# A change to a kernel

A Trainium2 kernel in raw Bass. Each change is traced through the code before it is run; then its result is given, and at the end why.

## The inputs

From the reference program:

~~~python
D_MODEL = 1024
BATCH = 1
SEQ = 512
DEPTH = 2
GRID_W = 64
CTX_LEN = 256
EPS = 1e-6
CONV_CH = 512
CONV_WIDTH = 31
N_HEADS = 8
QK_NOPE = 64
QK_ROPE = 32
V_HEAD = 64
Q_LORA = 256
KV_LORA = 128
ROPE_BASE = 10000.0
Q_BLOCK = 128
SC_CH = D_MODEL
SC_WIDTH = 3
N_EXPERTS = 64
TOP_K = 6
N_GROUPS = 8
TOPK_GROUPS = 4
D_EXPERT = 256
D_SHARED = 256
ROUTED_SCALE = 2.5
ROUTE_BLOCK = 128
N_EVEN = (DEPTH + 1) // 2
N_ODD = DEPTH // 2
IN_A = 2 * CONV_CH
IN_EVEN = IN_A + Q_LORA + KV_LORA + QK_ROPE
OUT_EVEN = CONV_CH + N_HEADS * V_HEAD
kernel_name = "hybrid_convmla_shortconv_moe_dit"
_drawn_inputs = setup_inputs
def setup_inputs(seed: int = 0) -> dict:
    key = jax.random.key(seed)
    ks = iter(jax.random.split(key, 40))
    def nrm(shape, scale):
        return jax.random.normal(next(ks), shape, jnp.float32) * scale
    def gain(shape):
        return 1.0 + nrm(shape, 0.05)
    D = D_MODEL
    return {
        "x": nrm((BATCH, SEQ, D), 1.0),
        "c": nrm((BATCH, D), 1.0),
        "ctx": nrm((BATCH, CTX_LEN, D), 1.0),
        "c_ctx": nrm((D,), 1.0),
        "ada_w": nrm((DEPTH, D, 6 * D), 0.5 * D ** -0.5),
        "ada_b": nrm((DEPTH, 6 * D), 0.02),
        "norm_mix_w": gain((DEPTH, D)),
        "norm_ffn_w": gain((DEPTH, D)),
        "ev_w_in": nrm((N_EVEN, D, IN_EVEN), D ** -0.5),
        "ev_conv_w": nrm((N_EVEN, CONV_WIDTH, 1, CONV_CH), CONV_WIDTH ** -0.5),
        "ev_conv_b": nrm((N_EVEN, CONV_CH), 0.02),
        "ev_ln_w": gain((N_EVEN, CONV_CH)),
        "ev_ln_b": nrm((N_EVEN, CONV_CH), 0.02),
        "ev_q_norm_w": gain((N_EVEN, Q_LORA)),
        "ev_kv_norm_w": gain((N_EVEN, KV_LORA)),
        "ev_w_uq": nrm((N_EVEN, Q_LORA, N_HEADS, QK_NOPE + QK_ROPE), Q_LORA ** -0.5),
        "ev_w_ukv": nrm((N_EVEN, KV_LORA, N_HEADS, QK_NOPE + V_HEAD), KV_LORA ** -0.5),
        "ev_w_out": nrm((N_EVEN, OUT_EVEN, D), OUT_EVEN ** -0.5),
        "od_w_in": nrm((N_ODD, D, 3 * SC_CH), D ** -0.5),
        "od_conv_w": nrm((N_ODD, SC_WIDTH, 1, SC_CH), SC_WIDTH ** -0.5),
        "od_w_out": nrm((N_ODD, SC_CH, D), SC_CH ** -0.5),
        "router_w": nrm((DEPTH, D, N_EXPERTS), D ** -0.5),
        "router_bias": nrm((DEPTH, N_EXPERTS), 0.01),
        "exp_w_gate": nrm((DEPTH, N_EXPERTS, D, D_EXPERT), D ** -0.5),
        "exp_w_up": nrm((DEPTH, N_EXPERTS, D, D_EXPERT), D ** -0.5),
        "exp_w_down": nrm((DEPTH, N_EXPERTS, D_EXPERT, D), D_EXPERT ** -0.5),
        "sh_w_gate": nrm((DEPTH, D, D_SHARED), D ** -0.5),
        "sh_w_up": nrm((DEPTH, D, D_SHARED), D ** -0.5),
        "sh_w_down": nrm((DEPTH, D_SHARED, D), D_SHARED ** -0.5),
        "final_norm_w": gain((D,)),
    }
def setup_inputs(seed=0):
    import zlib
    import numpy as np
    out = dict(_drawn_inputs(seed))
    spreads = {}
    factors = {'ev_q_norm_w': 2.899}
    for name, (base, spread) in spreads.items():
        noise = np.random.default_rng([zlib.crc32(name.encode()), seed]).standard_normal(out[name].shape)
        drawn = base * np.exp(spread * noise) if base else spread * noise
        out[name] = __import__('jax').numpy.asarray(drawn.astype(out[name].dtype))
    for name, factor in factors.items():
        out[name] = (out[name] * factor).astype(out[name].dtype)
    return out
~~~

## The kernel

This version passes the check below. Parts that the changes do not touch are left out, as marked.

~~~python
import concourse.bass as bass
from concourse import mybir
from contextlib import ExitStack
import numpy as np
P = 128
D = 1024
N = 512
NCTX = 256
KEYS = NCTX + N
KC = D // P
TT, TC = N // P, NCTX // P
CONV, TAPS = 512, 31
PAD = TAPS // 2
CC = CONV // P
HEADS, NOPE, ROPE, VH = 8, 64, 32, 64
QL, KVL = 256, 128
LAT = QL + KVL + ROPE
EXPERTS, TOPK, GROUPS, TOPG = 64, 6, 8, 4
# ... lines 19 to 29 left out
HB = 512
DEPTH = 2
UNIT = KC // 2 * 2 * DE
# ... lines 33 to 39 stand in the diff
        sem = lambda name: stack.enter_context(nc.semaphore(name))
        both = lambda name: [sem(f"{name}_{b}") for b in range(2)]
        layers = lambda name: [sem(f"{name}_l{l}") for l in range(DEPTH)]
        keep = lambda name, shape, dt=f32: stack.enter_context(nc.sbuf_tensor(name, shape, dt))
        h = keep("h", [P, TT, D])
        ident = keep("ident", [P, P])
        ones = keep("ones", [P, P])
        before = keep("before", [P, P])
        iota_row = keep("iota_row", [P, P])
# ... lines 49 to 58 stand in the diff
        b2b = keep("b2b", [P, D])
        def region():
            return ExitStack()
        rr = region()
        mr = lambda name, shape, dt=f32: rr.enter_context(nc.sbuf_tensor(name, shape, dt))
        score = mr("score", [P, TT, EXPERTS])
        sel = mr("sel", [P, TT, EXPERTS])
# ... lines 66 to 74 left out
        rbias = mr("rbias", [P, EXPERTS])
        nblk = mr("nblk", [P, EXPERTS])
        pend = mr("pend", [P, EXPERTS])
        bst = mr("bst", [P, EXPERTS])
        code = mr("code", [P, TT * TOPK])
        codei = mr("codei", [P, 2, TT * TOPK], i32)
        slotf = mr("slotf", [P, TT * TOPK])
# ... lines 82 to 90 stand in the diff
        rstd = keep("rstd", [P, 24])
        rope = keep("rope", [P, N])
# ... lines 93 to 97 left out
        m0 = lambda name, shape, dt=f32: r0.enter_context(nc.sbuf_tensor(name, shape, dt))
# ... lines 99 to 130 left out
        m0b = lambda name, shape, dt=f32: r0b.enter_context(nc.sbuf_tensor(name, shape, dt))
# ... lines 132 to 148 stand in the diff
        mm = lambda name, shape, dt=f32: rm.enter_context(nc.sbuf_tensor(name, shape, dt))
# ... lines 150 to 153 left out
        mr = lambda name, shape, dt=f32: rr.enter_context(nc.sbuf_tensor(name, shape, dt))
# ... lines 155 to 188 left out
        yl = ry.enter_context(nc.sbuf_tensor("yl", [P, 2, TOPK, D], f32))
# ... lines 190 to 192 left out
        pp = [stack.enter_context(nc.psum_tensor(f"pp{i}", [P, 2 * HB], f32)) for i in range(4)]
        bank = lambda i: pp[i // 2][:, (i % 2) * HB:(i % 2 + 1) * HB]
# ... lines 195 to 201 stand in the diff
        cw_ps = sem("cw_ps"); cw_out = sem("cw_out")
        wlat_in = sem("wlat_in"); wlat_swap = sem("wlat_swap"); wab_in = both("wab_in"); wab_used = sem("wab_used")
        wu_in = sem("wu_in"); wu_swap = sem("wu_swap"); wo_in = sem("wo_in")
        lat_ps = sem("lat_ps"); lat_out = sem("lat_out"); lat_sq = sem("lat_sq"); lat_var = sem("lat_var"); lat_std = sem("lat_std")
        lat_n = sem("lat_n"); latT_ps = sem("latT_ps"); latT_out = sem("latT_out")
# ... lines 207 to 212 left out
        q_ps = sem("q_ps"); qn_out = sem("qn_out"); qr_out = sem("qr_out")
        s_ps = sem("s_ps"); mx = sem("mx"); ex = sem("ex"); pt_ps = sem("pt_ps"); pt_out = sem("pt_out"); pv_ps = sem("pv_ps")
        o_out = sem("o_out"); oT_ps = sem("oT_ps"); oT_out = sem("oT_out")
        y_ps = sem("y_ps"); y_g = sem("y_g"); h_new = sem("h_new")
# ... lines 217 to 223 stand in the diff
        for name in ("w_in0 w_in1 w_in2 w_in3 w_in4 w_in5 x_in0 x_in1 yw0 yw1 ye0 ye1 yp0 yp1 xp0 x_used x_hi x_lo x_id y_id "
                     "gu_h gu s hm hp h_hi ho whg whd w_gu w_d fence").split():
            L[name] = [sem(name)] * DEPTH
        fin_o = sem("fin_o"); stored = sem("stored"); fw_in = sem("fw_in")
# ... lines 228 to 254 left out
        after = lambda b, i: (1, i) if b == 0 else (0, i + 1)
        prior = lambda b, i: (1, i - 1) if b == 0 else (0, i)
        Y3 = [y.rearrange("(t p e) d -> p t e d", p=P, e=8) for y in Y_dram]
        F3 = [f.rearrange("(t p) d -> p t d", p=P) for f in F_dram]
        adaw_d = [a["ada_w"][l].rearrange("(p k) n -> p k n", k=KC) for l in range(DEPTH)]
# ... lines 260 to 289 stand in the diff
                    sp.wait_ge(wab_used, ci - 1)
                for j in range(2):
                    sp.dma_start(wab[:, ci % 2, :, j, :], win_d[:, :, j * CONV + ci * P:j * CONV + (ci + 1) * P]).then_inc(wab_in[ci % 2], 16)
# ... lines 293 to 314 stand in the diff
                sp.dma_start(rw[:, :, :], a["router_w"][l].rearrange("(p k) e -> p k e", k=KC)).then_inc(s["rconst_in"], 16)
                sp.dma_start(rbias[:, :], a["router_bias"][l:l + 1, :].partition_broadcast(P).rearrange("p a d -> p (a d)")).then_inc(s["rconst_in"], 16)
                def half(r, name, j, u, src):
                    sp.dma_start(raw(r)[:, j * (UNIT // 2):(j + 1) * (UNIT // 2)].rearrange("p (k n) -> p k n", n=DE),
                                 src.rearrange("(p k) n -> p k n", k=KC)[:, u * KC // 2:(u + 1) * KC // 2, :]).then_inc(s[f"w_in{r}"], 16)
# ... lines 320 to 363 left out
                for t in range(TT):
                    if t >= 2:
# ... lines 366 to 372 stand in the diff
            sp.dma_start(b2b[:, :], a["final_norm_w"].rearrange("(a n) -> a n", a=1).partition_broadcast(P).rearrange("p a d -> p (a d)")).then_inc(fw_in, 16)
# ... lines 374 to 377 left out
        @block.gpsimd
# ... lines 379 to 396 stand in the diff
                for half in range(2):
# ... lines 398 to 408 left out
            pool.wait_ge(krc_out, 1)
            pool.wait_ge(wu_swap, 4)
            pool.wait_ge(pool_set, 6)
            for b in range(2):
# ... lines 413 to 421 stand in the diff
                last = pool.value_load(last_loop_pair[0:1, 2 * l:2 * l + 1], min_val=10, max_val=MAXP - 2) + 1
# ... lines 423 to 432 left out
                def gather(b, i, behind):
# ... lines 434 to 437 left out
                    def rows(n):
# ... lines 439 to 462 left out
                    gather(b, 0, False)
# ... lines 464 to 469 stand in the diff
            mmul = nc.tensor.matmul
            def split_mm(o, lh, ll, rh, rl, start, stop):
# ... lines 472 to 504 stand in the diff
            for ci in range(SCC):
# ... lines 506 to 512 stand in the diff
                    if n == 0:
                        pe.wait_ge(rn_done, TT + TC)
                    if n >= 2:
                        pe.wait_ge(t_out, n - 1)
# ... lines 517 to 535 left out
            for ci in range(CC):
# ... lines 537 to 539 left out
                for j in range(2):
# ... lines 541 to 546 stand in the diff
                    ins = nc.tensor.transpose(bank(j)[:, t * P:(t + 1) * P], cqs[:, t, j:QL:2], ident[:, :])
# ... lines 548 to 552 left out
            for t in range(TT):
                ins = nc.tensor.transpose(bank(3)[:, t * P:(t + 1) * P], cqs[:, t, QL:], ident[:, :])
# ... lines 555 to 562 stand in the diff
                mmul(bank(4 + t % 2), ckvT[:, t * P:(t + 1) * P], wukv[:, :, NOPE:], start=True, stop=True).then_inc(v_ps, 1)
# ... lines 564 to 568 left out
            for hd in range(HEADS):
                if hd >= 1:
                    pe.wait_ge(pt_out, TT * hd)
# ... lines 572 to 577 stand in the diff
                pe.wait_ge(kn_out, hd + 1)
                pe.wait_ge(qn_out, hd + 1)
                pe.wait_ge(qr_out, hd + 1)
# ... lines 581 to 588 left out
                for t in range(TT):
# ... lines 590 to 601 stand in the diff
                    for j in range(KEYS // P):
# ... lines 603 to 620 left out
            def mix_out(l, left, n_chunks, wv, base):
                for n in range(2 * TT):
                    t, half = n // 2, n % 2
# ... lines 624 to 633 left out
            def experts(l):
# ... lines 635 to 684 left out
                for q in range(TT):
                    ins = mmul(bank(0)[:, 0:EXPERTS], ones[:, :], mask[:, q, :], start=(q == 0), stop=(q == TT - 1))
# ... lines 687 to 693 stand in the diff
                for n in range(TT * TOPK):
                    pe.wait_ge(s["hot"], at(l, "hot", 2 * (n + 1)))
                    mmul(bank(0)[:, 0:COLS], hot_s[:, n % 4, :], hot_b[:, n % 4, :], start=(n == 0), stop=(n == TT * TOPK - 1)).then_inc(s["hot_used"], 1)
# ... lines 697 to 717 left out
                run_blocks(pe, last, step)
# ... lines 719 to 725 stand in the diff
                if k >= 2:
                    pe.wait_ge(t_out, 2 * KC + k - 1)
# ... lines 728 to 741 left out
            wo1v = wo1.rearrange("p b k n -> p (b k n)").rearrange("p (c n) -> p c n", n=D)
# ... lines 743 to 745 left out
        def _(act):
            act.wait_ge(c_in, 32)
            nc.scalar.activation(csil[:, :, :], ccol[:, :, :], ACT.Silu).then_inc(csil_ok, 1)
# ... lines 749 to 775 stand in the diff
                w = QL + KVL if t < TT else KVL
                nc.scalar.activation(cqs[:, t, QL + KVL - w:], bank(2 + t % 2)[:, 0:w], ACT.Copy).then_inc(lat_out, 1)
# ... lines 778 to 787 left out
            for ci in range(CC):
                act.wait_ge(wab_used, ci + 1)
# ... lines 790 to 796 stand in the diff
            act.wait_ge(latT_ps, 4)
            nc.scalar.activation(ckvT[:, 0:NCTX], bank(2)[:, 0:NCTX], ACT.Copy, scale=kvw[:, 0:1]).then_inc(latT_out, 1)
            nc.scalar.activation(ckvT[:, NCTX:], bank(3), ACT.Copy, scale=kvw[:, 0:1]).then_inc(latT_out, 1)
# ... lines 800 to 802 left out
            for hd in range(HEADS):
# ... lines 804 to 807 left out
                for t in range(TT):
# ... lines 809 to 812 left out
                    nc.scalar.activation(pe_[:, n % 2, :], pp[n % 2][:, 0:KEYS], ACT.Exp, bias=stat[:, n % 4, 0:1],
                                         accum_out=stat[:, n % 4, 1:2]).then_inc(ex, 1)
# ... lines 815 to 828 left out
            for ci in range(CC):
                act.wait_ge(dn, ci + 1)
                nc.scalar.activation(catT[:, 0, ci, :], cy[:, ci, :], ACT.Silu, scale=cvw[:, ci, TAPS + 1:TAPS + 2],
                                     bias=cvw[:, ci, TAPS + 2:TAPS + 3]).then_inc(ca_out, 1)
            def experts(l):
                s = {k: v[l] for k, v in L.items()}
                for t in range(TT):
                    act.wait_ge(h_new, 2 * (TT * l + t + 1))
                    nc.scalar.activation(yl[:, 1, 2 + t, :], h[:, t, :], ACT.Square, accum_out=ssq[:, t:t + 1]).then_inc(sq_done, 1)
                act.wait_ge(var_done, 2 + 2 * l)
                nc.scalar.activation(rstd[:, 0:TT], rstd[:, 0:TT], ACT.Sqrt).then_inc(std_done, 1)
                act.wait_ge(s["rconst_in"], at(l, "rconst_in", 32))
                nc.scalar.activation(rwh[:, :, :], rw[:, :, :], ACT.Copy).then_inc(s["rw_hi"], 1)
# ... lines 842 to 904 left out
            for t in range(TT):
                act.wait_ge(L["hfin"][0], TT)
# ... lines 907 to 913 stand in the diff
                if ci >= 2:
                    act.wait_ge(z_out, ci - 1)
                nc.scalar.activation(cgs[:, ci % 2, :], bank(2 + 3 * (ci % 2) + 1), ACT.Copy).then_inc(cg_out, 1)
# ... lines 917 to 923 left out
        def _(dve):
# ... lines 925 to 928 left out
            def link(ins):
# ... lines 930 to 958 stand in the diff
                V.tensor_scalar(rn[:, t, :], h[:, t, :] if t < TT else hc[:, t - TT, :], rstd[:, t:t + 1], None, ALU.mult).then_inc(rn_done, 1)
# ... lines 960 to 966 stand in the diff
            link(V.tensor_scalar(rstd[:, k0:k0 + TT + TC], ssq[:, k0:k0 + TT + TC], 1.0 / KVL, EPS, ALU.mult, ALU.add))
            V.reciprocal(rstd[:, q0:k0 + TT + TC], rstd[:, q0:k0 + TT + TC]).then_inc(lat_var, 1)
# ... lines 969 to 977 left out
            V.tensor_tensor(krT[R0:R1, NCTX:], rt[R0:R1, 0, :], rt[R0:R1, 1, :], ALU.add).then_inc(kr_out, 1)
            dve.wait_ge(pool_set, 6)
# ... lines 980 to 985 stand in the diff
                    link(V.tensor_scalar(cy[:, ci, :], vpad[:, ci, 0:N], cvw[:, ci, 0:1], cvw[:, ci, TAPS:TAPS + 1], ALU.mult, ALU.add))
# ... lines 987 to 995 left out
            for hd in range(HEADS):
# ... lines 997 to 1005 left out
                for t in range(TT):
# ... lines 1007 to 1009 left out
                    for _ in range(4):
# ... lines 1011 to 1016 stand in the diff
                pass
# ... lines 1018 to 1025 left out
            dve.wait_ge(cstd, 1)
            dve.wait_ge(d_done, CC)
# ... lines 1028 to 1034 stand in the diff
                    V.tensor_tensor(tmp[:, n % 2, :], bank(base + n % 2), g1b[:, cols], ALU.mult).then_inc(y_g, 1)
                    dve.wait_ge(y_g, 2 * TT * l + n + 1)
                    V.tensor_tensor(h[:, t, cols], h[:, t, cols], tmp[:, n % 2, :], ALU.add).then_inc(h_new, 1)
            residual(0, rt, 4)
            def bc(ap, shape):
# ... lines 1040 to 1048 stand in the diff
                    V.tensor_tensor(acc[:, t, :], acc[:, t, :], b2b[:, :], ALU.add).then_inc(s["f_done"], 1)
                dve.wait_ge(s["rw_hi"], at(l, "rw_hi", 1))
# ... lines 1051 to 1120 left out
                link(V.tensor_tensor_scan(pend[:, :], ones[:, 0:EXPERTS], nblk[:, :], 0.0, ALU.mult, ALU.add))
                link(V.tensor_scalar(junk_e[:, :], pend[:, :], iota_part[:, 0:1], None, ALU.is_le, ALU.add, accum_out=becol[:, :]))
# ... lines 1123 to 1130 stand in the diff
                link(V.tensor_reduce(code[:, :].rearrange("p (t k) -> p t k", k=TOPK), eqw[:, :, :, :], AX.X, ALU.add))
# ... lines 1132 to 1152 left out
                    V.tensor_scalar(hot_s[:, n % 4, :], iota_row[:, :], slotf[:, n:n + 1], None, ALU.is_equal).then_inc(s["hot"], 1)
                    V.tensor_scalar(hot_b[:, n % 4, :], iota_row[:, 0:COLS], blkf[:, n:n + 1], pair_val[:, t, k:k + 1], ALU.is_equal, ALU.mult).then_inc(s["hot"], 1)
                dve.wait_ge(s["be_ps"], at(l, "be_ps", 1))
                V.tensor_scalar(etab[:, :], bank(1)[0:1, 256:256 + COLS], float(EXPERTS - 1), None, ALU.min).then_inc(s["tables"], 1)
                link(V.tensor_scalar(last_loop_pair[:, 2 * l + 1:2 * l + 2], pend[0:1, EXPERTS - 1:EXPERTS], -3.0, None, ALU.add))
                V.tensor_scalar(last_loop_pair[:, 2 * l:2 * l + 1], last_loop_pair[:, 2 * l + 1:2 * l + 2], 1, None, ALU.logical_shift_right).then_inc(s["tables"], 1)
                dve.wait_ge(s["hot_used"], at(l, "hot_used", TT * TOPK))
                V.tensor_scalar(vtab[:, :], bank(0)[:, 0:COLS], float(EMPTY), None, ALU.add).then_inc(s["tables"], 1)
                dve.wait_ge(s["tables"], at(l, "tables", 3))
                V.tensor_scalar(ttab[:, :], vtab[:, :], 3, None, ALU.logical_shift_right).then_inc(s["tables"], 1)
# ... lines 1163 to 1166 left out
                def rows_lo(b, i):
                    for g in range(2):
                        dve.wait_ge(s["x_hi"], 2 * cn.n(b, i) + g + 1)
                        part = slice(g * KC // 2, (g + 1) * KC // 2)
# ... lines 1171 to 1198 left out
                for t in range(TT):
                    dve.wait_ge(s[f"yl_in{t % 2}"], at(l, f"yl_in{t % 2}", 16 * (t // 2 + 1)))
# ... lines 1201 to 1206 stand in the diff
            stats(0, TT, D, 3 * TT + TC, var_done)
# ... lines 1208 to 1214 stand in the diff
                dve.wait_ge(cg_out, ci + 1)
                dve.wait_ge(u3_ps, 3 * ci + 2)
                V.tensor_tensor(zz[:, b, 1:N + 1], bank(2 + 3 * b + 2), cgs[:, b, :], ALU.mult).then_inc(z_out, 1)
# ... lines 1218 to 1234 left out
def constants():
    half = ROPE // 2
# ... lines 1237 to 1240 left out
    cos, sin = np.cos(ang), np.sin(ang)
# ... lines 1242 to 1251 stand in the diff
    nc = bacc.Bacc("TRN2", target_bir_lowering=False, num_devices=1)
    arrays = {name: np.ascontiguousarray(inputs[name]) for name in NAMES}
# ... lines 1254 to 1261 stand in the diff
~~~

## The check

Each version is built for the chip and then run in the instruction-level simulator with its race detector on. The run must end, and the outputs must be finite and agree with the reference within bounds. A version can fail by a data race, a semaphore race, a deadlock, NaN or inf, wrong values, a read of memory that it has not written, or a refusal by the build. The simulator fills memory that was never written with NaN and refuses most reads of bytes that still belong to an earlier tile.

## Change 1, to the kernel above

~~~diff
--- before.py
+++ after.py
@@ -33,7 +33,7 @@
 def build(nc, a, out, scratch):
     f32, f32r, i32, u32 = mybir.dt.float32, mybir.dt.float32r, mybir.dt.int32, mybir.dt.uint32
     ALU, ACT, AX = mybir.AluOpType, mybir.ActivationFunctionType, mybir.AxisListType
-    F_dram, Y_dram = scratch
+    F_dram, Y_dram, M_dram = scratch
     x, c, ctx_in, c_ctx = a["x"], a["c"], a["ctx"], a["c_ctx"]
     stack = ExitStack()
     with stack:
@@ -49,10 +49,10 @@
         iota_part = keep("iota_part", [P, 1])
         pair_val = keep("pair_val", [P, TT, 8])
         one_over = keep("one_over", [P, P])
-        first_row = keep("first_row", [2, P])
         ccol = keep("ccol", [P, 2, KC])
         csil = keep("csil", [P, 2, KC])
-        acol = keep("acol", [P, 2, KC, 2])
+        acol = keep("acol", [P, 2, 2, KC])
+        nwcol = keep("nwcol", [P, DEPTH, KC])
         g1b = keep("g1b", [P, D])
         g2b = keep("g2b", [P, D])
         a2b = keep("a2b", [P, D])
@@ -82,9 +82,10 @@
         blkf = mr("blkf", [P, TT * TOPK])
         junk_e = mr("junk_e", [P, EXPERTS])
         rr.close()
-        nrow = keep("nrow", [2, D])
-        mrow = keep("mrow", [2, 2, D])
-        adab = keep("adab", [P, 2, HB])
+        nrow = keep("nrow", [P, D])
+        mrow = keep("mrow", [2, 2, HB])
+        adab = keep("adab", [2, 2, HB])
+        rt = keep("rt", [P, 2, HB])
         adaw = keep("adaw", [P, 2, KC, HB])
         last_loop_pair = keep("last_loop_pair", [1, 2 * DEPTH], i32)
         ssq = keep("ssq", [P, 24])
@@ -132,17 +133,17 @@
         catT = m0b("catT", [P, 2, CC, N])
         oo = m0b("oo", [P, TT, HEADS * VH])
         r0b.close()
-        rt = adab
         wo0 = adaw
         r1 = region()
         m1 = lambda name, shape, dt=f32: r1.enter_context(nc.sbuf_tensor(name, shape, dt))
         rn1 = m1("rn1", [P, TT, D])
         aT1 = m1("aT1", [P, KC, N])
-        w3 = m1("w3", [P, 3, KC, 3, P])
         zz = m1("zz", [P, 2, N + 2])
         cgs = m1("cgs", [P, 2, N])
         zt = m1("zt", [P, 2, N])
         oT1 = m1("oT1", [P, SCC, N])
+        gap1 = m1("gap1", [P, D - 4])
+        w3 = m1("w3", [P, 3, KC, 3, P])
         r1.close()
         wo1 = adaw
         rm = region()
@@ -195,7 +196,7 @@
         c_in = sem("c_in"); x_in = sem("x_in"); hc_in = sem("hc_in"); const_in = sem("const_in"); rows_in = sem("rows_in")
         q_const = sem("q_const"); pool_set = sem("pool_set")
         ada_in = both("ada_in"); ada_ps = sem("ada_ps"); ada_row = sem("ada_row")
-        ada_gain = sem("ada_gain"); ada_out_ps = sem("ada_out_ps"); ada_col = sem("ada_col"); ada_out = sem("ada_out"); nrow_in = sem("nrow_in")
+        mod_st = both("mod_st"); acol_in = sem("acol_in"); ada_col = sem("ada_col"); g1_in = sem("g1_in"); ab_in = sem("ab_in"); g2_in = sem("g2_in")
         csil_ok = sem("csil_ok")
         sq_done = sem("sq_done"); var_done = sem("var_done"); std_done = sem("std_done"); rn_done = sem("rn_done")
         t_ps = sem("t_ps"); t_out = sem("t_out")
@@ -217,7 +218,7 @@
         w3_in = [sem(f"w3_in{i}") for i in range(3)]
         u3_ps = sem("u3_ps"); cg_out = sem("cg_out"); z_out = sem("z_out"); o1_out = sem("o1_out")
         PER = {"f_done": TT, "f_stored": 16 * TT, "fT_ps": KC, "fT_out": KC, "lg_ps": 1, "sc_out": 1, "rt": 1,
-               "rk_in": 1, "rk_ps": 1, "hot": 2 * TT * TOPK, "hot_used": TT * TOPK, "tables": 4, "be_ps": 1, "rconst_in": 32,
+               "rk_in": 1, "rk_ps": 1, "places": 1, "hot": 2 * TT * TOPK, "hot_used": TT * TOPK, "tables": 4, "be_ps": 1, "rconst_in": 32,
                "rw_hi": 1, "rw_lo": 1, "fT_hi": KC, "comb": TT * TOPK, "hfin": TT, "yl_in0": 16 * TT // 2, "yl_in1": 16 * TT // 2}
         L = {name: [sem(name)] * DEPTH for name in PER}
         at = lambda l, name, n: PER[name] * l + n
@@ -260,30 +261,24 @@
         win_d = a["ev_w_in"][0].rearrange("(p k) n -> p k n", k=KC)
         w3_d = a["od_w_in"][0].rearrange("(p k) (j n) -> p k j n", k=KC, j=3)
         NSEC = 6
-        LAST_ROW = (1, 4)
+        SH1, SC1, G1, SH2, SC2, G2 = range(NSEC)
+        CHUNKS = 2 * NSEC
+        FIRST = 4
+        MID = 4
         @block.sync
         def _(sp):
             sp.dma_start(ccol[:, 0, :], c.rearrange("a (p k) -> (a p) k", k=KC)).then_inc(c_in, 16)
             sp.dma_start(ccol[:, 1, :], c_ctx.rearrange("(p k) -> p k", k=KC)).then_inc(c_in, 16)
             sp.dma_start(h[:, :, :], x[0].rearrange("(t p) d -> p t d", p=P)).then_inc(x_in, 16)
             sp.dma_start(hc[:, :, :], ctx_in[0].rearrange("(t p) d -> p t d", p=P)).then_inc(hc_in, 16)
-            def load_ada(l):
-                def load_norm(name, which):
-                    if which + 2 * l:
-                        sp.wait_ge(ada_gain, which + 2 * l)
-                    sp.dma_start(nrow[:, :], a[name][l:l + 1, :].partition_broadcast(2).rearrange("p a d -> p (a d)")).then_inc(nrow_in, 16)
-                load_norm("norm_mix_w", 0)
-                for n in range(2 * NSEC):
-                    m = 2 * NSEC * l + n
-                    if m >= 2:
-                        sp.wait_ge(ada_row, m - 1)
-                    if n == 8:
-                        load_norm("norm_ffn_w", 1)
-                    if l and n == 0:
-                        sp.wait_ge(h_new, 2 * TT)
-                    sp.dma_start(adaw[:, m % 2, :, :], adaw_d[l][:, :, n * HB:(n + 1) * HB]).then_inc(ada_in[m % 2], 16)
-                    sp.dma_start(adab[0:2, m % 2, :], a["ada_b"][l:l + 1, n * HB:(n + 1) * HB].partition_broadcast(2).rearrange("p a d -> p (a d)")).then_inc(ada_in[m % 2], 16)
-            load_ada(0)
+            def load_ada(m):
+                l, n = m // CHUNKS, m % CHUNKS
+                if m >= 2:
+                    sp.wait_ge(ada_row, m - 1)
+                sp.dma_start(adaw[:, m % 2, :, :], adaw_d[l][:, :, n * HB:(n + 1) * HB]).then_inc(ada_in[m % 2], 16)
+                sp.dma_start(adab[:, m % 2, :], a["ada_b"][l:l + 1, n * HB:(n + 1) * HB].partition_broadcast(2).rearrange("p a d -> p (a d)")).then_inc(ada_in[m % 2], 16)
+            for m in range(FIRST):
+                load_ada(m)
             sp.dma_start(wlat[:, :, 0:LAT], win_d[:, :, 2 * CONV:]).then_inc(wlat_in, 16)
             for ci in range(CC):
                 if ci >= 2:
@@ -293,22 +288,26 @@
                 if ci == 1:
                     sp.dma_start(wuq[:, :, :, 0:NOPE + ROPE], a["ev_w_uq"][0].rearrange("(p j) h d -> p j h d", j=2)).then_inc(wu_in, 16)
                     sp.dma_start(wukv[:, :, :], a["ev_w_ukv"][0]).then_inc(wu_in, 16)
-            sp.wait_ge(ada_row, 2 * NSEC)
+                    load_ada(FIRST)
+                    load_ada(FIRST + 1)
+            for m in range(FIRST + 2, DEPTH * CHUNKS):
+                load_ada(m)
             wo0v = wo0.rearrange("p b k n -> p (b k n)").rearrange("p (c n) -> p c n", n=D)
+            sp.wait_ge(ada_row, DEPTH * CHUNKS - 1)
             sp.dma_start(wo0v[:, 0:CC, :], a["ev_w_out"][0, 0:CONV, :].rearrange("(c p) n -> p c n", p=P)).then_inc(wo_in, 16)
+            sp.wait_ge(ada_row, DEPTH * CHUNKS)
             sp.dma_start(wo0v[:, CC:2 * CC, :], a["ev_w_out"][0, CONV:, :].rearrange("(p c) n -> p c n", c=CC)).then_inc(wo_in, 16)
+            def load_wo():
+                wo1v = wo1.rearrange("p b k n -> p (b k n)").rearrange("p (c n) -> p c n", n=D)
+                sp.dma_start(wo1v, a["od_w_out"][0].rearrange("(c p) n -> p c n", p=P)).then_inc(wo_in, 16)
             def load_short_conv():
                 for ci in range(SCC):
-                    if ci < 3:
-                        if ci == 0:
-                            sp.wait_ge(L["hfin"][0], TT)
-                    else:
+                    if ci == 3:
+                        load_wo()
+                    if ci >= 3:
                         sp.wait_ge(u3_ps, 3 * (ci - 2))
                     for j in range(3):
                         sp.dma_start(w3[:, ci % 3, :, j, :], w3_d[:, :, j, ci * P:(ci + 1) * P]).then_inc(w3_in[ci % 3], 16)
-                sp.wait_ge(ada_row, 4 * NSEC)
-                wo1v = wo1.rearrange("p b k n -> p (b k n)").rearrange("p (c n) -> p c n", n=D)
-                sp.dma_start(wo1v, a["od_w_out"][0].rearrange("(c p) n -> p c n", p=P)).then_inc(wo_in, 16)
             def experts(l):
                 s = {k: v[l] for k, v in L.items()}
                 sp.wait_ge(h_new, 2 * TT * (l + 1))
@@ -366,7 +365,6 @@
                         sp.wait_ge(s["comb"], at(l, "comb", TOPK * (t - 1)))
                     sp.dma_start(yl[:, t % 2, :, :], Y3[l][:, t, 0:TOPK, :]).then_inc(s[f"yl_in{t % 2}"], 16)
             experts(0)
-            load_ada(1)
             load_short_conv()
             experts(1)
             sp.wait_ge(L["hfin"][1], 2 * TT)
@@ -379,18 +377,38 @@
         def _(pool):
             for dst, name in ((ident, "k_ident"), (before, "k_before"), (rope, "k_rope")):
                 pool.dma_start(dst[:, :], a[name]).then_inc(const_in, 16)
-            pool.dma_start(first_row[:, :], a["k_first"]).then_inc(const_in, 16)
             pool.dma_start(crow[0:TAPS, :], a["ev_conv_w"][0].rearrange("t a n -> t (a n)")).then_inc(rows_in, 16)
             for j, name in enumerate(("ev_conv_b", "ev_ln_w", "ev_ln_b")):
                 pool.dma_start(crow[TAPS + j:TAPS + j + 1, :], a[name]).then_inc(rows_in, 16)
             pool.dma_start(orow[:, :], a["od_conv_w"][0].rearrange("t a n -> t (a n)")).then_inc(rows_in, 16)
             pool.dma_start(qnw[:, :], a["ev_q_norm_w"].rearrange("a (p j) -> p (a j)", j=2)).then_inc(q_const, 16)
             pool.dma_start(kvw[:, :], a["ev_kv_norm_w"].rearrange("a p -> p a")).then_inc(q_const, 16)
+            pool.dma_start(nwcol[:, :, :], a["norm_mix_w"].rearrange("l (p k) -> p l k", k=KC)).then_inc(q_const, 16)
             nc.gpsimd.memset(ones[:, :], 1.0).then_inc(pool_set, 1)
             nc.gpsimd.memset(one_over[:, :], 1.0 / CONV).then_inc(pool_set, 1)
             nc.gpsimd.iota(iota_row[:, :], pattern=[[1, P]], base=0, channel_multiplier=0, allow_small_or_imprecise_dtypes=True).then_inc(pool_set, 1)
             nc.gpsimd.iota(iota_part[:, :], pattern=[[0, 1]], base=0, channel_multiplier=1, allow_small_or_imprecise_dtypes=True).then_inc(pool_set, 1)
             nc.gpsimd.iota(pair_val[:, :, :], pattern=[[8 * P, TT], [1, 8]], base=-EMPTY, channel_multiplier=8, allow_small_or_imprecise_dtypes=True).then_inc(pool_set, 1)
+            def store_rows(m0, m1):
+                for m in range(m0, m1):
+                    pool.wait_ge(ada_row, m + 1)
+                    n = m % CHUNKS
+                    pool.dma_start(M_dram[m // CHUNKS][:, n * HB:(n + 1) * HB], mrow[:, m % 2, :]).then_inc(mod_st[m % 2], 16)
+            def rows_stored(m):
+                for b in range(2):
+                    pool.wait_ge(mod_st[b], 16 * m // 2)
+            def load_columns(l):
+                for sct in (SH1, SC1):
+                    pool.dma_start(acol[:, sct, :, :], M_dram[l][:, sct * D:(sct + 1) * D].rearrange("r (p k) -> p r k", k=KC)).then_inc(acol_in, 16)
+            def load_row(l, sct, dst, signal):
+                pool.dma_start(dst[:, :], M_dram[l][0:1, sct * D:(sct + 1) * D].partition_broadcast(P).rearrange("p a d -> p (a d)")).then_inc(signal, 16)
+            def load_ffn_rows(l):
+                load_row(l, SH2, b2b, ab_in)
+                load_row(l, SC2, a2b, ab_in)
+                pool.dma_start(nrow[:, :], a["norm_ffn_w"][l:l + 1, :].partition_broadcast(P).rearrange("p a d -> p (a d)")).then_inc(ab_in, 16)
+            store_rows(0, FIRST)
+            rows_stored(FIRST)
+            load_columns(0)
             pool.wait_ge(wlat_in, 16)
             q8 = ROPE // 4
             for ax in range(2):
@@ -413,9 +431,20 @@
                 if b:
                     pool.wait_ge(kr_copy, b)
                 nc.gpsimd.tensor_copy(kT[NOPE:NOPE + ROPE, b, :], krT[NOPE:NOPE + ROPE, :]).then_inc(kr_copy, 1)
+            store_rows(FIRST, CHUNKS)
+            rows_stored(CHUNKS)
+            load_row(0, G1, g1b, g1_in)
+            load_ffn_rows(0)
+            load_row(0, G2, g2b, g2_in)
+            store_rows(CHUNKS, DEPTH * CHUNKS)
+            rows_stored(DEPTH * CHUNKS)
+            pool.wait_ge(t_out, 2 * KC)
+            load_columns(1)
             def experts(l):
                 s = {k: v[l] for k, v in L.items()}
                 pool.wait_ge(h_new, 2 * TT * (l + 1))
+                if l + 1 < DEPTH:
+                    load_row(l + 1, G1, g1b, g1_in)
                 pool.wait_ge(kr_copy, 2)
                 pool.wait_ge(s["tables"], at(l, "tables", 4))
                 pool.wait_ge(s["f_stored"], at(l, "f_stored", 16 * TT))
@@ -464,6 +493,9 @@
                 run_blocks(pool, last, step)
                 scatter(1, last, True)
             experts(0)
+            load_ffn_rows(1)
+            pool.wait_ge(L["hfin"][0], TT)
+            load_row(1, G2, g2b, g2_in)
             experts(1)
         @block.tensor
         def _(pe):
@@ -472,33 +504,14 @@
                 mmul(o, lh, rh, start=start, stop=False)
                 mmul(o, lh, rl, start=False, stop=False)
                 return mmul(o, ll, rh, start=False, stop=stop)
-            def ada(l):
-                for sct in range(NSEC):
-                    for half in range(2):
-                        m = 2 * NSEC * l + 2 * sct + half
-                        pe.wait_ge(ada_in[m % 2], 32 * (m // 2 + 1))
-                        if m >= 2:
-                            pe.wait_ge(ada_row, m - 1)
-                        for k in range(KC):
-                            ins = mmul(bank(m % 2)[0:2, :], csil[:, :, k], adaw[:, m % 2, k, :], start=(k == 0), stop=(k == KC - 1))
-                        ins.then_inc(ada_ps, 1)
-                    m = NSEC * l + sct
-                    g = 2 * l + sum(q <= sct for q in LAST_ROW)
-                    pe.wait_ge(ada_gain, g) if sct in LAST_ROW else pe.wait_ge(ada_row, 2 * (m + 1))
-                    if sct < 2:
-                        if l or sct:
-                            pe.wait_ge(ada_col, 2 * l + sct)
-                        for k in range(KC):
-                            ins = mmul(bank(2)[:, 2 * k:2 * k + 2], mrow[:, m % 2, k:D:KC], ident[0:2, 0:2], start=True, stop=True)
-                        ins.then_inc(ada_out_ps, 1)
-                    else:
-                        for half in range(2):
-                            n = 8 * l + 2 * (sct - 2) + half
-                            if n >= 2:
-                                pe.wait_ge(ada_out, n - 1)
-                            ins = mmul(bank(4 + half), first_row[:, :], mrow[:, m % 2, half * HB:(half + 1) * HB], start=True, stop=True)
-                            ins.then_inc(ada_out_ps, 1)
-            pe.wait_ge(const_in, 64)
+            def ada_part(m, k0, k1, o):
+                if k0 == 0:
+                    pe.wait_ge(ada_in[m % 2], 32 * (m // 2 + 1))
+                for k in range(k0, k1):
+                    ins = mmul(o[0:2, :], csil[:, :, k], adaw[:, m % 2, k, :], start=(k == 0), stop=(k == KC - 1))
+                if k1 == KC:
+                    ins.then_inc(ada_ps, 1)
+            pe.wait_ge(const_in, 48)
             pe.wait_ge(rows_in, 80)
             for ci in range(CC):
                 ins = nc.tensor.transpose(bank(6)[:, ci * 40:ci * 40 + TAPS + 3], crow[:, ci * P:(ci + 1) * P], ident[0:TAPS + 3, 0:TAPS + 3])
@@ -506,7 +519,11 @@
                 ins = nc.tensor.transpose(bank(6)[:, 256 + ci * 4:256 + ci * 4 + 3], orow[:, ci * P:(ci + 1) * P], ident[0:3, 0:3])
             ins.then_inc(cw_ps, 1)
             pe.wait_ge(csil_ok, 1)
-            ada(0)
+            for m in range(FIRST):
+                if m >= 2:
+                    pe.wait_ge(ada_row, m - 1)
+                ada_part(m, 0, KC, bank(m % 2))
+            pe.wait_ge(ada_row, FIRST)
             for k in range(KC):
                 for part in range(2):
                     n = 2 * k + part
@@ -541,6 +558,12 @@
                     for k in range(KC):
                         ins = mmul(bank(6 + j), wab[:, ci % 2, k, j, :], aT[:, k, NCTX:], start=(k == 0), stop=(k == KC - 1))
                     ins.then_inc(u_ps if j == 0 else wab_used, 1)
+            pe.wait_ge(kr_out, 1)
+            pe.wait_ge(krc_out, 1)
+            for m in range(FIRST, FIRST + MID):
+                if m >= FIRST + 2:
+                    pe.wait_ge(ada_row, m - 1)
+                ada_part(m, 0, KC, bank(4 + m % 2))
             pe.wait_ge(lat_n, 2 * TT + TC)
             for j in range(2):
                 for t in range(TT):
@@ -555,8 +578,7 @@
             ins.then_inc(latT_ps, 1)
             pe.wait_ge(wu_in, 32)
             pe.wait_ge(latT_out, 4)
-            pe.wait_ge(kr_out, 1)
-            pe.wait_ge(krc_out, 1)
+            pe.wait_ge(ada_row, FIRST + MID)
             for t in range(TT + TC):
                 if t >= 2:
                     pe.wait_ge(vv_out, t - 1)
@@ -572,6 +594,7 @@
                 for n0, nn in ((0, HB), (HB, KEYS - HB)):
                     ins = mmul(pp[3][0:NOPE, n0:n0 + nn], wukv[:, hd, 0:NOPE], ckvT[:, n0:n0 + nn], start=True, stop=True)
                 ins.then_inc(kn_ps, 1)
+                pe.wait_ge(ada_row, FIRST + MID + 2 * hd)
                 for j in range(2):
                     ins = mmul(bank(5), wuq[:, j, hd, :], cqT[:, j, :], start=(j == 0), stop=(j == 1))
                 ins.then_inc(q_ps, 1)
@@ -590,12 +613,17 @@
                     n = hd * TT + t
                     if t + 1 < TT:
                         scores(t + 1)
+                    m, k0 = FIRST + MID + n // 2, n % 2 * KC // 2
+                    if n % 2 == 0:
+                        pe.wait_ge(ada_row, m)
+                    ada_part(m, k0, k0 + KC // 4, bank(5))
                     pe.wait_ge(ex, n + 1)
                     if n >= 1:
                         pe.wait_ge(pt_out, n)
                     for j in range(KEYS // P):
                         ins = nc.tensor.transpose(pp[3][:, j * P:(j + 1) * P], pe_[:, n % 2, j * P:(j + 1) * P], ident[:, :])
                     ins.then_inc(pt_ps, 1)
+                    ada_part(m, k0 + KC // 4, k0 + KC // 2, bank(5))
                     pe.wait_ge(pt_out, n + 1)
                     if n >= 1:
                         pe.wait_ge(o_out, n)
@@ -687,7 +715,7 @@
                 ins.then_inc(s["rk_ps"], 1)
                 tile_down(0)
                 tile_down(1)
-                pe.wait_ge(s["rt"], at(l, "rt", 1))
+                pe.wait_ge(s["places"], at(l, "places", 1))
                 mmul(bank(1)[0:1, 256:256 + COLS], becol[0:COLS, :], ident[0:COLS, 0:COLS], start=True, stop=True).then_inc(s["be_ps"], 1)
                 tile_gu(2)
                 tile_gu(3)
@@ -719,7 +747,6 @@
                 hidden_T(1, cn.block(1, last))
                 down(1, cn.block(1, last), cn.split(1, last, 2))
             experts(0)
-            ada(1)
             for k in range(KC):
                 if k == 0:
                     pe.wait_ge(rn_done, TT + TC + TT)
@@ -749,27 +776,22 @@
             def squares(src, n0, cols):
                 for n, (row, junk) in enumerate(src):
                     nc.scalar.activation(junk, row, ACT.Square, accum_out=ssq[:, n0 + n:n0 + n + 1]).then_inc(sq_done, 1)
-            def ada(l):
-                for n in range(8):
-                    dst = (g1b, b2b, a2b, g2b)[n // 2]
-                    act.wait_ge(ada_out_ps, 10 * l + 2 + n + 1)
-                    nc.scalar.activation(dst[:, (n % 2) * HB:(n % 2 + 1) * HB], bank(4 + n % 2), ACT.Copy).then_inc(ada_out, 1)
             act.wait_ge(x_in, 16)
             act.wait_ge(hc_in, 16)
             squares([(h[:, t, :], rn[:, t, :]) for t in range(TT)] + [(hc[:, t, :], rn[:, TT + t, :]) for t in range(TC)], 0, D)
             act.wait_ge(var_done, 1)
             nc.scalar.activation(rstd[:, 0:TT + TC], rstd[:, 0:TT + TC], ACT.Sqrt).then_inc(std_done, 1)
-            ada(0)
             def modulate_T(k0, ks, parts, dst, n0):
                 for k in range(ks):
                     for part in range(parts):
                         n = n0 + parts * k + part
                         act.wait_ge(t_ps, n + 1)
                         if n == n0:
-                            act.wait_ge(ada_col, 2 * (n0 > 0) + 2)
+                            act.wait_ge(acol_in, 64 if n0 else 32)
+                            act.wait_ge(ada_col, 2 if n0 else 1)
                         o = dst[:, k, NCTX:] if parts == 2 and part == 0 else (dst[:, k, 0:NCTX] if part else dst[:, k, :])
                         nc.scalar.activation(o, bank(n % 2)[:, 0:(NCTX if part else N)], ACT.Identity,
-                                             scale=acol[:, 1, k, part:part + 1], bias=acol[:, 0, k, part:part + 1]).then_inc(t_out, 1)
+                                             scale=acol[:, 1, part, k:k + 1], bias=acol[:, 0, part, k:k + 1]).then_inc(t_out, 1)
             modulate_T(0, KC, 2, aT, 0)
             for t in range(TT + TC):
                 act.wait_ge(lat_ps, t + 1)
@@ -790,7 +812,7 @@
                 if ci >= 2:
                     act.wait_ge(v_out, ci - 1)
                 nc.scalar.activation(csg[:, ci % 2, :], bank(7), ACT.Sigmoid).then_inc(sg_out, 1)
-            act.wait_ge(q_const, 32)
+            act.wait_ge(q_const, 48)
             for j in range(2):
                 act.wait_ge(latT_ps, j + 1)
                 nc.scalar.activation(cqT[:, j, :], bank(j), ACT.Copy, scale=qnw[:, j:j + 1]).then_inc(latT_out, 1)
@@ -907,7 +929,6 @@
                 nc.scalar.activation(rn1[:, t, :], h[:, t, :], ACT.Square, accum_out=ssq[:, t:t + 1]).then_inc(sq_done, 1)
             act.wait_ge(var_done, 3)
             nc.scalar.activation(rstd[:, 0:TT], rstd[:, 0:TT], ACT.Sqrt).then_inc(std_done, 1)
-            ada(1)
             modulate_T(0, KC, 1, aT1, 2 * KC)
             for ci in range(SCC):
                 act.wait_ge(u3_ps, 3 * ci + 1)
@@ -930,29 +951,22 @@
                 mark(ins)
                 dve.wait_ge(chain, steps[0])
             V = nc.vector
-            cum = (1, 2, 4, 6, 8, 10)
             def stats(n0, n1, width, squares, done):
                 if squares:
                     dve.wait_ge(sq_done, squares)
                 link(V.tensor_scalar(rstd[:, n0:n1], ssq[:, n0:n1], 1.0 / width, EPS, ALU.mult, ALU.add))
                 V.reciprocal(rstd[:, n0:n1], rstd[:, n0:n1]).then_inc(done, 1)
-            def ada(l):
-                for sct in range(NSEC):
-                    sg_ = NSEC * l + sct
-                    if sg_ >= 2:
-                        dve.wait_ge(ada_out_ps, 10 * l + cum[sct - 2] if sct >= 2 else 10 * (l - 1) + cum[sct + 4])
-                    for half in range(2):
-                        m = 2 * sg_ + half
-                        dve.wait_ge(ada_ps, m + 1)
-                        V.scalar_tensor_tensor(mrow[:, sg_ % 2, half * HB:(half + 1) * HB], bank(m % 2)[0:2, :], 1.0 if sct in LAST_ROW else 0.0,
-                                               adab[0:2, m % 2, :], ALU.add, ALU.add).then_inc(ada_row, 1)
-                    if sct in LAST_ROW:
-                        dve.wait_ge(ada_row, 2 * sg_ + 2)
-                        dve.wait_ge(nrow_in, 16 * (2 * l + LAST_ROW.index(sct) + 1))
-                        V.tensor_tensor(mrow[:, sg_ % 2, :], mrow[:, sg_ % 2, :], nrow[:, :], ALU.mult).then_inc(ada_gain, 1)
-                    if sct < 2:
-                        dve.wait_ge(ada_out_ps, 10 * l + sct + 1)
-                        V.tensor_copy(acol[:, sct, :, :], bank(2)[:, 0:2 * KC].rearrange("p (k j) -> p k j", j=2)).then_inc(ada_col, 1)
+            def ada_row_of(m, src):
+                dve.wait_ge(ada_ps, m + 1)
+                if m >= 2:
+                    dve.wait_ge(mod_st[m % 2], 16 * (m // 2))
+                V.tensor_tensor(mrow[:, m % 2, :], src[0:2, :], adab[:, m % 2, :], ALU.add).then_inc(ada_row, 1)
+            def column_gains(l):
+                dve.wait_ge(q_const, 48)
+                dve.wait_ge(acol_in, 32 * (l + 1))
+                for r in range(2):
+                    ins = V.scalar_tensor_tensor(acol[:, SC1, r, :], acol[:, SC1, r, :], 1.0, nwcol[:, l, :], ALU.add, ALU.mult)
+                ins.then_inc(ada_col, 1)
             stats(0, TT + TC, D, TT + TC, var_done)
             dve.wait_ge(std_done, 1)
             for t in range(TT + TC):
@@ -960,7 +974,9 @@
             dve.wait_ge(cw_ps, 1)
             V.tensor_copy(cvw[:, :, :], bank(6)[:, 0:CC * 40].rearrange("p (c n) -> p c n", n=40)[:, :, 0:TAPS + 3]).then_inc(cw_out, 1)
             V.tensor_copy(odw[:, :, :], bank(6)[:, 256:256 + SCC * 4].rearrange("p (c n) -> p c n", n=4)[:, :, 0:3]).then_inc(cw_out, 1)
-            ada(0)
+            for m in range(FIRST):
+                ada_row_of(m, bank(m % 2))
+            column_gains(0)
             dve.wait_ge(lat_sq, 2 * TT + TC)
             q0, k0 = 8, 8 + TT
             mark(V.tensor_scalar(rstd[:, q0:k0], ssq[:, q0:k0], 1.0 / QL, EPS, ALU.mult, ALU.add))
@@ -980,6 +996,8 @@
             for ci in range(CC):
                 dve.wait_ge(sg_out, ci + 1)
                 V.tensor_tensor(vpad[:, ci, PAD:PAD + N], bank(6), csg[:, ci % 2, :], ALU.mult).then_inc(v_out, 1)
+            for m in range(FIRST, FIRST + MID):
+                ada_row_of(m, bank(4 + m % 2))
             def conv_steps():
                 for ci in range(CC):
                     dve.wait_ge(v_out, ci + 1)
@@ -1011,6 +1029,8 @@
                         next(conv, None)
                     dve.wait_ge(ex, n + 1)
                     link(V.reciprocal(stat[:, n % 4, 2:3], stat[:, n % 4, 1:2]))
+                    if n % 2:
+                        ada_row_of(FIRST + MID + n // 2, bank(5))
                     dve.wait_ge(pv_ps, n + 1)
                     V.tensor_scalar(oo[:, t, hd * VH:(hd + 1) * VH], bank(4)[:, 0:VH], stat[:, n % 4, 2:3], None, ALU.mult).then_inc(o_out, 1)
             for _ in conv:
@@ -1028,7 +1048,7 @@
             for ci in range(CC):
                 V.tensor_tensor(cy[:, ci, :], cy[:, ci, :], csg[:, 0, :], ALU.mult).then_inc(dn, 1)
             def residual(l, tmp, base):
-                dve.wait_ge(ada_out, 8 * l + 2)
+                dve.wait_ge(g1_in, 16 * (l + 1))
                 for n in range(2 * TT):
                     t, cols = n // 2, slice(n % 2 * HB, (n % 2 + 1) * HB)
                     dve.wait_ge(y_ps, 2 * TT * l + n + 1)
@@ -1040,9 +1060,10 @@
                 return ap.to_broadcast(shape)
             def experts(l):
                 s = {k: v[l] for k, v in L.items()}
+                dve.wait_ge(ab_in, 48 * (l + 1))
+                link(V.scalar_tensor_tensor(a2b[:, :], a2b[:, :], 1.0, nrow[:, :], ALU.add, ALU.mult))
                 stats(0, TT, D, TT + TC + TT + 2 * TT * l, var_done)
                 dve.wait_ge(std_done, 2 + 2 * l)
-                dve.wait_ge(ada_out, 8 * l + 8)
                 dve.wait_ge(h_new, 2 * TT * (l + 1))
                 for t in range(TT):
                     link(V.scalar_tensor_tensor(acc[:, t, :], h[:, t, :], rstd[:, t:t + 1], a2b[:, :], ALU.mult, ALU.mult))
@@ -1123,8 +1144,9 @@
                 V.tensor_tensor(bst[:, :], pend[:, :], nblk[:, :], ALU.subtract).then_inc(s["rt"], 1)
                 dve.wait_ge(s["rt"], at(l, "rt", 1))
                 link(V.tensor_scalar(bst[:, :], bst[:, :], float(P), None, ALU.mult))
-                link(V.tensor_tensor(sel[:, :, :], bank(1)[:, 0:TT * EXPERTS].rearrange("p (t e) -> p t e", e=EXPERTS),
-                                     bc(bst[:, :].unsqueeze(1), [P, TT, EXPERTS]), ALU.add))
+                V.tensor_tensor(sel[:, :, :], bank(1)[:, 0:TT * EXPERTS].rearrange("p (t e) -> p t e", e=EXPERTS),
+                                bc(bst[:, :].unsqueeze(1), [P, TT, EXPERTS]), ALU.add).then_inc(s["places"], 1)
+                dve.wait_ge(s["places"], at(l, "places", 1))
                 for t in range(TT):
                     ins = V.tensor_tensor(eqw[:, t, :, :], eq[:, t, :, :], bc(sel[:, t, :].unsqueeze(1), full[:1] + full[2:]), ALU.mult)
                 link(ins)
@@ -1201,6 +1223,8 @@
                     for k in range(TOPK):
                         V.scalar_tensor_tensor(acc[:, t, :], yl[:, t % 2, k, :], wts[:, t, k:k + 1], acc[:, t, :], ALU.mult, ALU.add).then_inc(s["comb"], 1)
                         dve.wait_ge(s["comb"], at(l, "comb", TOPK * t + k + 1))
+                    if t == 0:
+                        dve.wait_ge(g2_in, 16 * (l + 1))
                     link(V.tensor_tensor(acc[:, t, :], acc[:, t, :], g2b[:, :], ALU.mult))
                     V.tensor_tensor(h[:, t, :], h[:, t, :], acc[:, t, :], ALU.add).then_inc(s["hfin"], 1)
             experts(0)
@@ -1208,7 +1232,7 @@
             dve.wait_ge(std_done, 3)
             for t in range(TT):
                 V.tensor_scalar(rn1[:, t, :], h[:, t, :], rstd[:, t:t + 1], None, ALU.mult).then_inc(rn_done, 1)
-            ada(1)
+            column_gains(1)
             link(V.memset(zz[:, :, :], 0.0))
             for ci in range(SCC):
                 b = ci % 2
@@ -1242,10 +1266,8 @@
     rope = np.zeros((P, N), np.float32)
     rope[NOPE:NOPE + ROPE] = np.stack([cos, cos], 1).reshape(ROPE, N)
     rope[NOPE + ROPE:] = np.stack([-sin, sin], 1).reshape(ROPE, N)
-    first = np.zeros((2, P), np.float32)
-    first[0] = 1.0
     return {"k_ident": np.eye(P, dtype=np.float32), "k_before": np.triu(np.ones((P, P), np.float32), 1),
-            "k_rope": rope, "k_first": first}
+            "k_rope": rope}
 def kernel(**inputs):
     import concourse.bacc as bacc
     from concourse.bass_utils import run_bass_kernel_spmd
@@ -1254,8 +1276,8 @@
     arrays.update(constants())
     aps = {name: nc.dram_tensor(f"in_{name}", v.shape, mybir.dt.from_np(v.dtype), kind="ExternalInput").ap() for name, v in arrays.items()}
     out = nc.dram_tensor("out", (1, N, D), mybir.dt.float32, kind="ExternalOutput").ap()
-    scratch = [[nc.dram_tensor(f"{name}{l}", (rows, D), mybir.dt.float32, kind="Internal").ap() for l in range(DEPTH)]
-               for name, rows in (("rows_for_experts", N), ("rows_of_experts", N * 8))]
+    scratch = [[nc.dram_tensor(f"{name}{l}", shape, mybir.dt.float32, kind="Internal").ap() for l in range(DEPTH)]
+               for name, shape in (("rows_for_experts", (N, D)), ("rows_of_experts", (N * 8, D)), ("modulation", (2, 6 * D)))]
     build(nc, aps, out, scratch)
     result = run_bass_kernel_spmd(nc, [{f"in_{name}": v for name, v in arrays.items()}], core_ids=[0])
     return result.results[0]["out"]
~~~

### Trace

1. Hunks in order.
- Scratch gains `M_dram`.
- `first_row` goes. `acol` becomes [P,2,2,KC] and `nwcol` is added. `nrow` gets 128 partitions, `mrow` and `adab` shrink, and `rt` becomes its own buffer.
- Region `r1` is reordered: `w3` moves last, behind `gap1`.
- Semaphores `mod_st`, `acol_in`, `g1_in`, `ab_in`, `g2_in` and `places` are new; `ada_gain`, `ada_out_ps`, `ada_out` and `nrow_in` go.
- SP loads all 24 ada chunks in layer 0, `w3` loads lose the `hfin` wait, and `wo1` loads at `ci == 3`.
- Pool stores modulation rows to DRAM and reloads them as columns and broadcasts.
- PE runs ada chunks 0-3 on banks 0/1, 4-7 on banks 4/5, and 8-23 on bank 5 inside attention.
- ACT and DVE lose `ada(l)`. DVE gains `ada_row_of` and `column_gains`.
- `sel` signals `places`, and the bank 1 matmul waits for it. `k_first` goes.

2. Space. `nrow` keeps 4096 bytes per partition, `mrow` drops 8192 to 4096, `rt` adds 4096, `first_row` frees 512 and `nwcol` adds 64. The persistent total shrinks by 448 bytes. `r1` gains the 4080 bytes of `gap1` in an overlay whose siblings are not fully printed, so no sum can be formed.

3. Can two increments confuse `mod_st`? The store of m waits `ada_row >= m+1`. DVE writes row m after `mod_st[m % 2] >= 16*(m//2)`. For m=2 that is 16, so store 0 has landed; for m=6 it is 48 and for m=23 it is 176. One store per slot is in flight at a time. `rows_stored(4)` asks 32 of each, `rows_stored(12)` 96 and `rows_stored(24)` 192, all full counts. The DRAM reads therefore follow landed writes, which is the completion rule of the Trainium skill's DMA page.

4. SP slots. `load_ada(m)` waits `ada_row >= m-1`, so row m-2, which shares the slot, is finished. m=2 waits 1, m=12 waits 11, m=23 waits 22. `ada_in[m%2]` reaches 32*(m//2+1) with both DMAs of a chunk. `wo0v[:,0:CC]` is 4096 floats, exactly slot 0. Its last chunk is m=22 and the wait is 23. The second half waits 24. Both close.

5. Start-up cycle? DVE rows 2 and 3 need Pool stores 0 and 1. Before those Pool has only constant DMAs, memsets and iotas. PE m=2 waits `ada_row` 1. `column_gains(0)` waits `acol_in` 32, two DMAs that follow `rows_stored(4)`. ACT waits `ada_col` 1. PE's transposes wait `ada_row >= 4` before reusing banks 0/1. No cycle. `nwcol` is the third `q_const` DMA and both printed waits ask 48. `const_in` now has three DMAs and PE waits 48; other waits on it, if any, are in left-out lines.

6. Middle chunks. PE waits `kr_out` and `krc_out` before banks 4/5. For m=6 it waits `ada_row` 5. DVE m=6 needs `mod_st[0] >= 48`, hence store 4, which Pool issues after the `kr_copy` copies. Those need `krc_out`, `wu_swap`, `pool_set` and key data. SP issues the `wu` loads at ci=1 before its later ada loads, so Pool is not held by chunk 6. PE's `ada_row >= 8` frees banks 4/5 before the values matmuls.

7. Attention chunks. m = 8 + n//2, k0 = 0 or 4. For n=0, parts 0-2 and 2-4 run; for n=1, 4-6 and 6-8 with `ada_ps`. At n=31, m=23. Can bank 5 be disturbed mid-group? Q for head hd waits `ada_row >= 8+2*hd`, and the first part follows `qn_out` and `qr_out`. Between parts, scores use banks 0-3, probability transposes banks 6/7, and pv bank 4. The bank used by the `oT` transposes is left out, so nothing is claimed for it. DVE reads bank 5 at odd n before waiting on `pv_ps`, and PE's m=9 start waits `ada_row` 9, which came at n=1. No cycle there: `ada_ps` precedes PE's wait for `pt_out`.

8. Is the shared `chain` or in-place work unsafe? `column_gains` writes two disjoint rows in place, both operands SBUF starting at partition 0. The second carries the increment, and the PSUM page calls the VectorE queue strict FIFO. `a2b` is linked before use. `mrow` output and inputs use partitions 0-1, with one PSUM source. Legal.

9. Broadcast rewrites. `load_columns(1)` waits `t_out` 16, after every layer 0 modulate read. `g1b` for layer 1 loads after `h_new` 8, past all `V.tensor_tensor(tmp..., g1b)`. `load_ffn_rows(1)` follows Pool's `experts(0)`, which waited for `f_stored`, after all `a2b`/`b2b` use. `g2b` waits `hfin` 4. Counts: `g1_in` 16/32, `ab_in` 48/96, `g2_in` 16/32; each second batch is issued after DVE passed the first wait.

10. `places`: one increment per layer. PE writes bank 1 after DVE has read its ranks. The wait also covers `becol`, linked earlier. The matmul that follows feeds `etab`; no cycle, since DVE waits `be_ps` later.

11. `w3` without `hfin`. Bytes in `r1`, summing sizes alone: rn1 0-16384, aT1 to 32768, zz to 36880, cgs to 40976, zt to 45072, oT1 to 61456, gap1 to 65536, w3 to 102400. SP's last wait before the loads is `comb` 12, while DVE still reads `yl` (49152 bytes) and `acc`. `w3` must miss both. The gap's odd size puts it at about 64 KiB, matching a 49152-byte `yl` plus a 16384-byte tile. The starting offsets of `yl` and `acc` are in left-out lines.

12. The same reorder moves oT1 from about 81936 to about 45072. ACT writes `yl[:, 1, 2 + t, :]` after `h_new >= 2*(TT*l+t+1)`. In layer 1 with t=0 that is 10, while PE still reads oT1 for later chunks. The junk rows lie at yl base + 32768 + 4096t. With base 0, t=0..2 cover 32768-45056, below oT1, and t=3 follows the last chunk. With base 16384, t=0 covers 49152-53248 inside oT1, an unordered pair. The printed lines do not fix the base, so this stays a possible fault.

13. `wo1` loads at ci=3 into `adaw`. Layer 0's `wo0` reads ended before SP's `h_new >= 8`, and ada is complete. Closed for these two uses. `zz`, `cgs` and `zt` are written after `hfin`, when `acc` and `yl` are finished.

14. Weighing. Every new semaphore count and printed buffer reuse closes. The riskiest new accesses are the early `w3` load and the relocated oT1 against the ACT scratch rows; the first appears to be handled by `gap1` at about 65536, the second rests on an unseen base. If something fails, a data race there is likeliest. The forecast is a pass with real doubt.

Verdict before the run: it passes the check (chance of passing: 63 in 100).

### Result

The version failed with a data race.

~~~text
RaceCondition: Single-core race (core 0)
WRITE(rbias) without proper synchronization with prior op READ(mrow) that updates mod_st_0 to 192, but this WRITE only waited on mod_st_0 >= 176. Both are SDMA packets (numbered per (queue, engine) ring, over the whole run, in the order their producers registered them): prior is packets on SWDGE queue 0 (qPoolDynamic) engines 0,1 (#40 on engine 0); current is packets on HWDGE queue of SP (qSPDynamicHW) engines 0,1,2,3,4,5,6,7,8,9,10,11,12,13,14,15 (#66 on engine 0): different DMA queues, and nothing but a waited semaphore orders packets across queues. Remedy: wait the earlier DMA's semaphore b [cut]
Prior Instruction I-1044 :  PL DMACopy wait:S[ada_row]>=23 out=[dt.float32@modulation1_set+5120:[[6144, 2], [1, 512]]] in=[dt.float32@mrow_set:[[1024, 2], [1, 512]]] queue=qPoolDynamic mode=Copy oob_is_err=True cce_op=AluOpType.bypass single_packet=False ant_dge_precooked=False  update:S[mod_st_0]+=16
Current Instruction I-145 :  SP DMACopy out=[dt.float32@rbias_set:[[64, 128], [1, 64]]] in=[dt.float32@in_router_bias_set:[[0, 128], [1, 64]]] queue=qSPDynamicHW mode=Copy oob_is_err=True cce_op=AluOpType.bypass single_packet=False ant_dge_precooked=True  update:S[rconst_in]+=16
~~~

## Trying a fix

SP's write of `rbias` overlaps the bytes that Pool's store I-1044 reads from `mrow`. `rr.close()` frees the routing tiles' space before `nrow` and `mrow` are allocated, so they share bytes. I-1044 waits `ada_row` 23 and is chunk 22: the twelfth even store, taking `mod_st_0` to 192. DVE's last even wait is for row 22, `16 * (22 // 2)` = 176, all that SP inherits. `store_rows(CHUNKS, DEPTH * CHUNKS)` brought the late read in; nothing on SP's path waits for its landing. Odd chunk 23 has the same slip: 192 against 176. The message's remedy is cut. SP needs both full counts before either routing constant load. Waiting there also covers ACT and DVE, whose printed routing work follows `rconst_in` or `rw_hi`.

~~~diff
--- before.py
+++ after.py
@@ -312,4 +312,6 @@
                 s = {k: v[l] for k, v in L.items()}
                 sp.wait_ge(h_new, 2 * TT * (l + 1))
+                for stored_rows in mod_st:
+                    sp.wait_ge(stored_rows, 16 * DEPTH * CHUNKS // 2)
                 sp.dma_start(rw[:, :, :], a["router_w"][l].rearrange("(p k) e -> p k e", k=KC)).then_inc(s["rconst_in"], 16)
                 sp.dma_start(rbias[:, :], a["router_bias"][l:l + 1, :].partition_broadcast(P).rearrange("p a d -> p (a d)")).then_inc(s["rconst_in"], 16)
~~~

Each parity has twelve stores of 16, so both waits ask 192, the reachable final count, and layer 1 finds them already met. Pool issues those stores before its `experts(0)` and they need only `ada_row`, which SP has already waited to 24, so no cycle forms. No space changes. The doubt lies in what this early stop hid: the early `w3` load against `acc` and `yl`, and the relocated `oT1` against ACT's scratch rows in `yl`. Their bases are not printed. Chance of passing: 70 in 100.

The patched version failed with a data race.

~~~text
RaceCondition: Single-core race (core 0)
WRITE(zt) without proper synchronization with prior op WRITE(yl) which is Activation instruction #932, but this WRITE is only synchronized with Activation instructions through #929.
Prior Instruction I-5890 : ACT Activation wait:S[h_new]>=14 out=[dt.float32@yl_set+10240:[[12288, 128], [1, 1024]], dt.float32@ssq_set+2:[[24, 128], [1, 1]]] in=[dt.float32@h_set+2048:[[4096, 128], [1, 1024]], 0, 1, 0] func=ActivationFunctionType.Square  update:S[sq_done]++1
Current Instruction I-7698 : DVE TensorTensor wait:S[y_ps]>=15 out=[dt.float32@zt_set:[[1024, 128], [1, 512]]] in=[dt.float32@pp0_set:[[1024, 128], [1, 512]], dt.float32@g1b_set:[[1024, 128], [1, 512]]] op=AluOpType.mult  update:S[y_g]++1
~~~

### A second try, on top of the first

The `rbias` fault is gone; another that it hid now shows. ACT's Square I-5890 waits `h_new` 14, so l=1, t=2. It writes 4096 bytes at `yl` float 10240, byte 40960. DVE's I-7698 waits `y_ps` 15: n=6 of layer 1's residual, writing `zt` slot 0. The reorder put `zt` at about bytes 40976 to 45072 of `r1`; the overlap makes a shared `yl` base likely. `h_new` 14 proves only n=0 to 5 done, while n=6 and 7 still use `zt` and do not wait for ACT. Before the reorder, `zt` lay 36864 bytes higher, above all of `yl` on that base. Every square must wait for the whole residual, `2 * TT * (l + 1)`. That also covers `oT1` reads and needs no unseen base.

~~~diff
--- before.py
+++ after.py
@@ -858,5 +858,5 @@
                 s = {k: v[l] for k, v in L.items()}
                 for t in range(TT):
-                    act.wait_ge(h_new, 2 * (TT * l + t + 1))
+                    act.wait_ge(h_new, 2 * TT * (l + 1))
                     nc.scalar.activation(yl[:, 1, 2 + t, :], h[:, t, :], ACT.Square, accum_out=ssq[:, t:t + 1]).then_inc(sq_done, 1)
                 act.wait_ge(var_done, 2 + 2 * l)
~~~

ACT now squares after `h_new` 8 or 16. The last increment follows every `zt` access and, through `y_ps`, every PE read of `oT1`. DVE's residual waits for Pool's `g1_in`, for PE and for itself, never for these squares, and `sq_done` is awaited only later, so no cycle forms and no count or space total changes. This run got past layer 0 and the `w3` loads. What remains is layer 1's expert part, whose reuse of the region's bytes is partly unprinted. Chance of passing: 82 in 100.

The patched version passed the check.

The passing run confirms both cures: the 192 waits and the later squares, no longer beside the residual. The `yl` base was inferred. "Every square must wait" is false: on that base t=0 and 1 end at byte 40960, below `zt`; only layer 1's t=2 needed it, so their overlap, and layer 0's, is given up. The stores do not "need only `ada_row`": Pool's `rows_stored(CHUNKS)` precedes them. The first message names only `rbias` and `mod_st_0`; that SP needs the odd count too, and before the `rw` load, rests on offsets that are not printed. The patched version was not run on a chip.

## Why change 1 failed

The first rule is in the message and in the Trainium skill's page on DMA bandwidth and descriptors: between DMAs on different queues, the queues themselves give no order, and a waited completion semaphore does. Before the change no DMA read `mrow`. PE read its layer 0 rows before attention in its own program, so SP's `h_new` wait followed them.

A chip has the same hazard: a late store would send router bias into layer 1's gate. How often that would happen on a chip was not measured.

The second fault needs a different rule. The Trainium skill's architecture overview says that the engines run in parallel and synchronize only through semaphores. A count that rises inside a loop proves only the iterations counted, so scratch rows written during the residual have to avoid every buffer that its remaining iterations use. On the inferred base, placement above `yl` protected `zt` before the reorder. On a chip the Square could overwrite a product in `zt` before DVE adds it to `h`.

The trace in hindsight. No step visited the overlay of `rr` on `mrow`. Step 2 counted the sizes of `nrow` and `mrow` and passed over `rr.close()` just above them. Step 3 proved `mod_st` counts for DVE and Pool only, and never asked who next writes the bytes that the last two stores read. The printed `rbias = mr(...)`, `rr.close()` and `mrow = keep(...)`, with 176 against 192, showed where to look; which routing tile meets `mrow` depends on sizes in left-out lines, and the message settles it for `rbias`.

Step 12 came close to the second fault. It computed that on base 0 the junk rows t=0 to 2 cover 32768 to 45056, but compared them with `oT1` alone. Step 11 had already listed `zt` up to 45072, starting where `cgs` ends at 40976. Setting row t=2 against `zt`, and asking which residual iterations remain after `h_new` 14, finds the race.

Step 13 cleared `zt` by `hfin`, which ends layer 0's use of `yl` and says nothing of ACT's squares in layer 1. Step 14 then said that every printed buffer reuse closes, which is false. It did name the ACT scratch rows as a risk, though against the wrong neighbour.

To carry over. When a change turns a buffer's reader into a DMA, or moves buffers inside a shared region, list every name that shares the bytes, and check that each later writer is ordered, by its own wait or through another engine's, after the last access itself: the last store's full semaphore count, or the last loop iteration that still uses the buffer, not a count that merely frees a slot.
